# A change to a kernel

A Trainium2 kernel in raw Bass. Each change is traced through the code before it is run; then its result is given, and at the end why.

## The inputs

From the reference program:

~~~python
D_MODEL = 1024
BATCH = 1
SEQ = 1024
DEPTH = 1
DEC_BATCH = 8
DEC_SEQ = 1
PAST_LEN = 4096
PAGE_SIZE = 128
GLA_HEADS = 4
GLA_DK = 64
GLA_DV = 128
GLA_GATE_RANK = 16
GLA_GATE_TEMP = 16.0
GLA_CHUNK = 64
NSA_HEADS = 8
NSA_KV_HEADS = 2
NSA_GROUP = NSA_HEADS // NSA_KV_HEADS
NSA_HEAD_DIM = 64
CMP_LEN = 32
CMP_STRIDE = 16
CMP_HIDDEN = 128
SEL_BLOCK = 64
SEL_TOPK = 16
WINDOW = 512
NSA_QBLK = 64
D_FF = 4 * D_MODEL
EPS = 1e-6
NEG_SCORE = -1e9
FORCE_SCORE = 1e9
GLA_QK_W = GLA_HEADS * GLA_DK
GLA_V_W = GLA_HEADS * GLA_DV
NSA_Q_W = NSA_HEADS * NSA_HEAD_DIM
NSA_KV_W = NSA_KV_HEADS * NSA_HEAD_DIM
MIX_WIDTH = GLA_V_W + NSA_Q_W
IN_SIZES = (GLA_QK_W, GLA_QK_W, GLA_V_W, GLA_V_W, GLA_GATE_RANK, NSA_Q_W, 6 * NSA_KV_W, 3 * NSA_HEADS)
IN_WIDTH = 2 * GLA_QK_W + 2 * GLA_V_W + GLA_GATE_RANK + NSA_Q_W + 6 * NSA_KV_W + 3 * NSA_HEADS
kernel_name = 'hymba_gla_nsa_sandwich_decoder_step'
~~~

The reference program's inputs, by name, type and shape:

~~~text
x_prompt: float32 [1, 1024, 1024]
x_sample: float32 [8, 1, 1024]
cache_nsa_kv: float32 [1, 320, 128, 4, 2, 64]
state_nsa_win: float32 [1, 8, 512, 2, 2, 64]
state_gla: float32 [1, 8, 4, 64, 128]
page_table: int32 [8, 32]
norm_mix_pre: float32 [1, 1024]
norm_mix_post: float32 [1, 1024]
w_in: float32 [1, 1024, 2856]
w_gla_gate: float32 [1, 16, 256]
b_gla_gate: float32 [1, 256]
gla_norm: float32 [1, 128]
w_cmpk_1: float32 [1, 32, 64, 128]
pe_cmpk: float32 [1, 32, 64]
w_cmpk_2: float32 [1, 128, 64]
w_cmpv_1: float32 [1, 32, 64, 128]
pe_cmpv: float32 [1, 32, 64]
w_cmpv_2: float32 [1, 128, 64]
w_out: float32 [1, 1024, 1024]
norm_ffn_pre: float32 [1, 1024]
norm_ffn_post: float32 [1, 1024]
w_ff_up: float32 [1, 1024, 4096]
w_ff_down: float32 [1, 4096, 1024]
~~~

## The kernel

This version passes the check below. Parts that the changes do not touch are left out, as marked.

~~~python
from contextlib import ExitStack
import concourse.bass as bass
from concourse import mybir
FP32 = mybir.dt.float32
INT32 = mybir.dt.int32
ALU = mybir.AluOpType
ACT = mybir.ActivationFunctionType
AX = mybir.AxisListType
ds = bass.ds
D = 1024
T = 1024
B = 8
N = T + B
P = 128
KD = D // P
CH = N // 3
PAST = 4096
# ... lines 18 to 24 left out
CLEN, CSTR, CHID = 32, 16, 128
# ... lines 26 to 38 left out
NCS = (PAST + 1 - CLEN) // CSTR + 1
# ... lines 40 to 61 left out
    M.X = sb("X", [P, QT, D])
    M.hT = sb("hT", [P, KD, N])
    M.Zf = sb("Z", [P, 24 * N])
    M.Z = M.Zf[:, :].rearrange("p (a n) -> p a n", n=N)
    M.ring = sb("ring", [P, 4096])
    M.wt = M.ring[:, :].rearrange("p (s k c) -> p s k c", s=2, c=P)
    M.srow = sb("srow", [P, 4128])
    M.misc = sb("misc", [P, 2560])
    M.Xs = M.misc[0:B, 0:D]
    M.rows = M.srow[:, 0:2 * D].rearrange("p (a d) -> p a d", a=2)
    M.norm_steps = 0
    M.dense = None
    M.ident = sb("ident", [P, P])
    M.ones = sb("ones", [P, P])
    M.nw = sb("nw", [P, 2, KD])
    M.eps = sb("eps", [P, 1])
    M.one = sb("one", [P, 1])
    M.gn = sb("gn", [P, 1])
    M.bg = sb("bg", [P, 2])
    M.wg = sb("wg", [RANK, 256])
    M.gt = sb("gt", [P, QT, NGATE])
    M.sg = sb("sg", [B, 3, B])
    M.zs = sb("zs", [P, 22, B])
    M.pn = sb("pn", [1, 2 * H])
    M.pages = M.Z[:, Z_Q, 0:B * NPAGES].bitcast(INT32)
    M.idx = sb("idx", [P, B * 4], mybir.dt.uint32)
    M.pick = sb("pick", [P, 8], mybir.dt.uint32)
    M.PS = ctx.enter_context(nc.psum_tensor("PS", [P, 8, 512], FP32))
    M.wsm = M.Zf[:, 23 * N:23 * N + KD * (RANK + NGATE)].rearrange("p (k c) -> p k c", k=KD)
    M.mid_steps = 0
    M.sems = {}
# ... lines 93 to 96 left out
    M.sem = sem
    M.passing = []
    def sem_of_stage(name):
        M.sems[name] = nc.alloc_semaphore(name=name)
        M.passing.append(name)
        return M.sems[name]
    M.sem_of_stage = sem_of_stage
def end_of_stage(nc, M):
    nc.clear_and_free_semaphores([M.sems.pop(name) for name in M.passing])
    M.passing = []
# ... lines 107 to 146 left out
class Seven:
    def __init__(self, M, kinds, parts, sums, before=None):
# ... lines 149 to 152 left out
        self.last = self.opening = None
        self.s1, self.s2, self.s4 = (sums[:, i * 512:(i + 1) * 512].rearrange("p (k c) -> p k c", c=P) for i in range(3))
        self.base = dict(prod=0, act=0, dve=0, sums=0, load=[0, 0]) if before is None else before.end()
    def end(self):
        b, NP = self.base, len(self.kinds)
        return dict(prod=b["prod"] + 7 * NP, sums=b["sums"] + 4 * NP,
# ... lines 159 to 169 left out
    def wait_sums(self, eng, n, count):
        eng.wait_ge(self.sums_r, self.base["sums"] + 4 * n + count)
# ... lines 172 to 242 left out
        self.nc, self.M, self.use, self.front, self.back, self.early = nc, M, use, front, back, early
# ... lines 244 to 292 left out
        nc, M, n, t = self.nc, self.M, self.toks(i), self.order[i]
# ... lines 294 to 348 left out
def phase_norms(nc, M, A, O, block, norm, feed=None):
# ... lines 350 to 393 left out
    def _(pe):
        def turn_back(i):
# ... lines 396 to 407 left out
        for i in range(NT + PLAG):
            if front is not None and norm.early <= i < NT:
                norm.turn(pe, i)
            if back is not None and i >= PLAG:
                turn_back(i - PLAG)
# ... lines 413 to 415 left out
    def _(act):
        if use == 0:
            nc.scalar.activation(st[:, 1, NT - 1:NT], M.one[:, 0:1], ACT.Sqrt, scale=1.0)
        def diagonal(i):
# ... lines 420 to 423 left out
            nc.scalar.activation(diag[0:n, i % 2, 0:n], M.ident[0:n, 0:n], ACT.Copy, scale=st[0:n, 3, i:i + 1])\
# ... lines 425 to 486 left out
def sample_constants(M):
# ... lines 488 to 496 left out
    K.selr, K.cmpb, K.gsum = take(32), take(NCS), take(16, 16)
# ... lines 498 to 502 left out
    K.pm, K.c32, K.off, K.ptf = scratch[:, 177:178], scratch[:, 178:179], scratch[:, 179:180], scratch[:, 180:244]
    K.which = M.X[:, 7, 7972 - 7 * D:7980 - 7 * D]
    return K
def gate_seg(M, a, h, n=HN):
# ... lines 507 to 513 left out
def phase_project(nc, M, A, O):
# ... lines 515 to 527 left out
    M.pe = M.misc[:, 192:224].rearrange("p (v j) -> p v j", v=2)
    M.w2 = M.misc[:, 224:352].rearrange("p (v d) -> p v d", v=2)
    M.slope = M.misc[:, 608:616].rearrange("p (k g) -> p k g", k=KVH)
    M.qsc = M.misc[:, 616:620]
    M.nsl = M.misc[:, 620:628].rearrange("p (g k x) -> p g k x", g=G4, k=KVH)
    M.tri = M.misc[:, 628:756]
    M.eg = M.misc[:, 2400:2416].rearrange("p (b a) -> p b a", a=2)
    M.ends = M.misc[:, 2432:2464].rearrange("p (a c) -> p a c", a=2)
    M.state = Xf[:, 0:2048].rearrange("p (b a v) -> p b a v", b=B, a=2)
    M.w1 = M.ring[:, :].rearrange("p (v j f) -> p v j f", v=2, f=CHID)
# ... lines 538 to 569 left out
    with nc.Block() as block_:
        @block_.sync
        def _(sp):
            def store(t):
# ... lines 574 to 590 left out
            for n in range(2, NP):
                for t in in_slots(7 * (n - 2), 7 * (n - 1)):
                    store(t)
# ... lines 594 to 630 left out
        def _(pool):
# ... lines 632 to 641 left out
            def sample_numbers():
                for h in range(H):
                    pool.memset(M.slope[:, h // G4, h % G4:h % G4 + 1], 2.0 ** (-8.0 * (h + 1) / H)).then_inc(slr, 1)
                for r, pat, base, cm in ((K.post, [[1, 2], [0, 8], [4, 16]], 0, 0), (K.biasw, [[1, P]], 0, 0),
                                         (K.cmpb, [[CSTR, NCS]], CLEN - 1 - PAST, 0), (K.offrow, [[1, 4], [0, 8], [4, 4]], 0, 0),
# ... lines 647 to 723 left out
        def _(act):
            def kv_rows(t):
# ... lines 726 to 729 left out
                if s == 0:
# ... lines 731 to 733 left out
                    nc.scalar.activation(st[0:n, s, 0:512], M.PS[0:n, 4, :], ACT.Copy)
                    nc.scalar.activation(st[0:n, s, 512:768], M.PS[0:n, 5, 0:256], ACT.Copy).then_inc(rows[0], 1)
# ... lines 736 to 773 left out
            for n in range(NP):
                for e in range(7):
                    slot = 7 * n + e
                    if slot == 0:
                        act.wait_ge(small, 1)
                        for h in range(2):
                            nc.scalar.activation(M.Z[0:RANK + NGATE, Z_SM, h * HN:(h + 1) * HN]
                                                 .rearrange("p (c n) -> p c n", n=CW),
                                                 M.PS[64 * h:64 * h + RANK + NGATE, 4 + 2 * h:6 + 2 * h, 0:CW],
                                                 ACT.Copy).then_inc(smv, 1)
# ... lines 784 to 814 left out
                    if n < AT_Q:
                        nc.scalar.activation(out, bank_view(M, n, e), ACT.Copy).then_inc(st_.act, 1)
# ... lines 817 to 977 left out
def phase_mid(nc, M, A, O):
# ... lines 979 to 996 left out
    M.hb = M.misc[:, 604:606]
    M.kcT, M.vcp = M.misc[:, 0:NCP], M.misc[:, 64:64 + P]
# ... lines 999 to 1015 left out
    with nc.Block() as block:
# ... lines 1017 to 1076 left out
        def _(pe):
# ... lines 1078 to 1120 left out
            def outputs(t):
# ... lines 1122 to 1140 left out
            def turn_back(t):
# ... lines 1142 to 1174 left out
            for t in range(QT):
                if t >= 2:
                    turn_back(t - 2)
# ... lines 1178 to 1186 left out
                outputs(t)
            turn_back(QT - 2)
            pe.wait_ge(soe, 2)
            nc.tensor.matmul(M.PS[:, VT, 32:64], M.ones[:, :], sq32, start=True, stop=True).then_inc(so, 1)
            turn_back(QT - 1)
# ... lines 1192 to 1200 left out
        def _(act):
            def vk_new():
                act.wait_ge(vtd, 1)
                for a in range(2):
                    nc.scalar.activation(vr[a], M.PS[0:B, VT, 256 * a:256 * (a + 1)], ACT.Copy)
                nc.scalar.activation(kr, M.PS[0:B, KT, 0:256], ACT.Copy).then_inc(vke, 1)
            def vk(t):
# ... lines 1208 to 1210 left out
                nc.scalar.activation(vtk[:, t % 2], M.PS[:, VT, :].rearrange("p (a n) -> p a n", n=P), ACT.Copy)
                if t - 2 in CONV_AT:
                    v = CONV_AT.index(t - 2)
                    act.wait_ge(conv, v + 1)
                    nc.scalar.activation(hid[:, v, :, :].rearrange("p h n -> p (h n)"), M.PS[:, KT, 256:256 + 2 * NCP], ACT.Copy)
                    nc.scalar.activation(M.hb[:, v:v + 1], M.PS[:, KT, 256 + 2 * NCP:257 + 2 * NCP], ACT.Copy).then_inc(hbr, 1)
                nc.scalar.activation(kltk[:, t % 2], M.PS[:, KT, 0:256].rearrange("p (a n) -> p a n", n=P), ACT.Copy)\
                  .then_inc(vke, 1)
            def out(t):
# ... lines 1220 to 1222 left out
                nc.scalar.activation(Osb[:, t % 2].rearrange("p (q a) n -> p q (a n)", q=2), M.PS[:, OB:OB + 2, 0:256],
                                     ACT.Copy).then_inc(oev, 1)
# ... lines 1225 to 1235 left out
            for t in range(QT):
# ... lines 1237 to 1240 left out
                if t == QT - 1:
                    act.wait_ge(so, 1)
                    nc.scalar.activation(o32.rearrange("p (a q b) -> p q a b", a=2, q=2),
                                         M.PS[:, VT:VT + 2, 0:16].rearrange("p q (a b) -> p q a b", b=B), ACT.Copy)\
# ... lines 1245 to 1256 left out
            nc.scalar.activation(M.kcT, M.PS[:, OB, 0:NCP], ACT.Copy)
            nc.scalar.activation(M.vcp[0:NCP, :], M.PS[0:NCP, OB + 1, 0:P], ACT.Copy)
        @block.vector
        def _(dve):
# ... lines 1261 to 1294 left out
            def sums(t):
# ... lines 1296 to 1316 left out
            for t in range(QT):
# ... lines 1318 to 1326 left out
                sums(t)
# ... lines 1328 to 1370 left out
def phase_attend(nc, M, A, O, block):
    PW = T + RWIN + 64
    SEL0, WIN0, CMP0 = 0, T, T + RWIN
    CMP, SEL, WINB = 0, 1, 2
# ... lines 1375 to 1391 left out
    def chunks(n):
        qt, gp, j0, ls, lw = shape(n)
        out = [[(SEL, c // 512, c, min(512, ls - c))] for c in range(0, ls, 512)]
# ... lines 1395 to 1403 left out
    def pieces(n):
        qt, gp, j0, ls, lw = shape(n)
        return (SEL, SEL0, ls), (WINB, WIN0, lw), (CMP, CMP0, NCP)
    def tiles(n):
        qt, gp, j0, ls, lw = shape(n)
        return ([(SEL, SEL0 + c, P, c // P) for c in range(0, ls, P)]
# ... lines 1410 to 1417 left out
    M.all_groups, M.all_units, M.all_chunks = first_group[NSU], NSU, first_chunk[NSU]
# ... lines 1419 to 1471 left out
    def _(act):
        def exps(n, g, k):
# ... lines 1474 to 1483 left out
        def move(n, j):
# ... lines 1485 to 1488 left out
            nc.scalar.activation(ptile[gc % 4][0:w, :], M.PS[0:w, 4 + gc % 2, :], ACT.Copy).then_inc(moved[0], 1)
        def y_out(n):
            qt, gp = SU[n]
            act.wait_ge(pvg, first_group[n + 1])
            nc.scalar.activation(M.hT[:, 4 + 2 * gp:6 + 2 * gp, qt * P:(qt + 1) * P],
                                 M.PS[:, 6 + n % 2, 0:2 * P].rearrange("p (g n) -> p g n", g=2), ACT.Copy)\
              .then_inc(yev, 1)
        def weigh(n, g):
            m = 2 * n + g
            act.wait_ge(rcr, m + 1)
            for kvh, br, c, w in weighted(n, on_scalar=True):
                last = nc.scalar.activation(p_of(n, g, kvh)[:, c:c + w], p_of(n, g, kvh)[:, c:c + w], ACT.Copy,
                                            scale=rc[:, m % NSLOT, br, kvh:kvh + 1])
            last.then_inc(norma, 1)
        for n in range(-2, NSU):
            J = stages(n)
            for i in range(J):
# ... lines 1506 to 1512 left out
                for k in share(12, i, J):
                    if k < 6 and 0 <= n + 1 < NSU:
                        exps(n + 1, 1, k)
                    if k >= 6 and n + 2 < NSU:
                        exps(n + 2, 0, k - 6)
# ... lines 1518 to 1579 left out
    def _(pe):
# ... lines 1581 to 1611 left out
        def values(n, j):
# ... lines 1613 to 1623 left out
        for n in range(-2, NSU):
            J = stages(n)
            for i in range(J):
                for j in pair(n, i):
                    turn(n, j)
                for j in pair(n, i - 1):
                    values(n, j)
# ... lines 1631 to 1633 left out
            for j in pair(n, J - 1):
                values(n, j)
def phase_sample(nc, M, A, O, block_, norm):
    K, S = M.K, M.sem
    NG, NS, NPAIR, R, NT4 = 8, 4, B // 2, 16, 8
    EVENS, NODD = 128, NCS // 2
# ... lines 1640 to 1649 left out
    hid = M.srow[:, 512:512 + 4 * NCS].rearrange("p (v h n) -> p v h n", v=2, h=2)
# ... lines 1651 to 1653 left out
    kcT, kwT = Zf[:, 11008:11008 + NCS], Zf[:, 11264:11776]
    tab2 = M.srow[0:R, 3584:3844].rearrange("p (a j) -> p a j", a=NPAIR)
    tab1, pint, pflt = Zf[0:R, 10240:10305], Zf[0:R, 10308:10436].bitcast(INT32), Zf[0:R, 10436:10564]
    marks, places, pages_of = Zf[0:R, 10564:10629], Zf[0:R, 10632:10648], Zf[0:R, 10648:10664]
    tags, spread = Zf[0:R, 10664:10680], Zf[0:R, 10680:10744].rearrange("p (c s) -> p c s", c=4)
# ... lines 1659 to 1661 left out
    pcT = M.misc[:, 64:96].rearrange("p (n x) -> p n x", n=2)
    Sw = [M.misc[:, 352:481], M.misc[:, 606:735]]
    pc = M.misc[0:R, K.spare:K.spare + 256]
    imp = M.misc[0:R, K.spare + 256:K.spare + 256 + NSELS]
# ... lines 1666 to 1668 left out
    cmax, cneg, csum, crec, top, Mx = st[0:R, 28:29], st[0:R, 29:30], st[0:R, 30:31], st[0:R, 31:32], st[0:R, 32:40], st[0:2, 40:72]
    win = A["state_nsa_win"][0].rearrange("b (c p) w h d -> b w p c (h d)", p=P)
    def tail(p, at, n, rows=P):
        base = 20224 if p < NPAIR - 1 else 0
# ... lines 1673 to 1704 left out
    kwt, kwe, ws, wsv = S("kw_turned"), S("kw_moved"), S("win_scores"), S("win_scores_moved")
    epe, eact, edve = S("choice_on_tensor"), S("choice_on_scalar"), S("choice_on_vector")
# ... lines 1707 to 1712 left out
    CEX, PCV = range(1, 3)
    SNV, CMX, IMR, LST, PCG, IDX, SEL = range(1, 8)
# ... lines 1715 to 1718 left out
        return 6 * b + what
    def on_cmb(b, v, what):
        return 6 * b + 3 * v + what
    def choice_pe(p, what):
        return 5 * p + what
    def choice_act(p, what):
        return 2 * p + what
    def choice_dve(p, what):
        return 7 * p + what
    def on_pe(p, what):
        return 12 * p + what
    def on_act(p, what):
        return 8 * p + what
    def on_dve(p, what):
# ... lines 1733 to 1739 stand in the diff
    def sequences(tau, off):
        b = tau - off
        return b // 16 if b >= 0 and b % 16 == 0 and b // 16 < B else None
    def pairs(tau, off):
        b = sequences(tau, off)
        return b // 2 if b is not None and b % 2 == 1 else None
    def group(tau):
        b, i = divmod(tau, 16)
        return (b, i // 2) if i % 2 == 1 and b < B else None
    def mix_slot(s):
        n, i = divmod(s, 7)
        return n, st_mix.order(n)[i]
    def mix_bank(n, e):
        return 4 if e in (M5, M3) else bank_of(M, n, e)
# ... lines 1754 to 1760 left out
    def late_bank(p):
        return 5 if p < NPAIR - 1 else 7
# ... lines 1763 to 1765 left out
    def _(pool):
# ... lines 1767 to 1773 left out
        def pick(p, q):
            if q == 0:
                pool.wait_ge(edve, choice_dve(p, IDX))
# ... lines 1777 to 1788 left out
        pool.iota(tab2[:, :, 0:64].rearrange("p a (m e) -> p a m e", e=2), pattern=[[0, NPAIR], [2048, 32], [1025, 2]],
# ... lines 1790 to 1803 left out
        for tau in range(LAST):
            for q in range(4):
                if pairs(tau, PICK0 + 2 * q) is not None:
                    pick(pairs(tau, PICK0 + 2 * q), q)
# ... lines 1808 to 1811 left out
            for n in range(KD // 2):
                if tau == (136 if n == 0 else MIX0 + 12 + 14 * (n - 1)):
# ... lines 1814 to 1816 left out
    def _(sp):
        def window_rows(p):
            if p >= 1:
                sp.wait_ge(tpe, on_pe(p - 1, PV))
            if p == NPAIR - 1:
# ... lines 1822 to 1838 left out
            if kh == 0:
                gla = A["w_out"][0, 0:GH * DV].rearrange("(k p) c -> p k c", p=P)
                sp.dma_start(out_piece(i), gla[:, :, c]).then_inc(wol, 16)
                return
            nsa = A["w_out"][0, GH * DV:].rearrange("(q g d) c -> q d g c", q=KVH, d=HD)
            for q in range(KVH):
                sp.dma_start(out_piece(i)[q * HD:(q + 1) * HD], nsa[q, :, :, c]).then_inc(wol, 16)
        sp.wait_ge(S("pv_group"), M.all_groups)
        table = A["page_table"].rearrange("(a c) m -> c a m", c=2)
        window_keys(0)
        for b2 in range(2):
            sp.dma_start(pint[8 * b2:8 * b2 + 8, :].rearrange("p (a m) -> p a m", a=NPAIR),
                         table[b2:b2 + 1].to_broadcast([8, NPAIR, NPAGES])).then_inc(pgl, 16)
        for tau in range(LAST):
            if sequences(tau, 14) is not None and sequences(tau, 14) + 1 < B:
# ... lines 1854 to 1860 stand in the diff
                sp.wait_ge(xt, NG * B)
                mix_weights(sp, M, A, 0)
                sp.dma_start(M.hT[:, 4:8, 0:T], kept_rows(O)[:, 4:8, :]).then_inc(back, 16)
                mix_weights(sp, M, A, 1)
            if tau == 140:
                sp.wait_ge(conv, on_conv(B, 0))
                for i in range(2):
                    out_weights(i)
            for n in range(2, KD // 2):
# ... lines 1870 to 1876 stand in the diff
                mix_loads(sp, M, A)
    @block_.tensor
    def _(pe):
        def conv_piece(b, i):
            for m in range(3 * i, 3 * i + 3):
                what, j = ((VV, 0), (VV, 1), (UV, 0), (WV, 0), (UV, 1), (WV, 1))[m // 8], m % 8
                kind, v = what
                if j == 0:
                    if what == (VV, 0):
                        pe.wait_ge(xt, NG * b + 4)
                    if what == (UV, 0):
                        pe.wait_ge(xt, NG * b + 8)
                        pe.wait_ge(first, 2 * b + 1)
                    if what == (WV, 0):
# ... lines 1891 to 1899 left out
                r, e = j // 2, j % 2
                w = {VV: w1s[:, v, 1, j, :], UV: w1s[:, v, 0, j, :], WV: wab[v][:, j, :]}[kind]
                x = {VV: x2[0][:, r, v, :, e, :], UV: x2[1][:, r, v, :, e, :], WV: both_c[:, r, v, :, e, :]}[kind]
                last = nc.tensor.matmul(product(kind, v), w, x, start=(j == 0), stop=(j == 7))
                if j == 7:
                    last.then_inc(conv, 1)
        def window_keys(b):
            pe.wait_ge(wkl, 16 * (b + 1))
            if b >= 1:
                pe.wait_ge(kwe, b)
            for c in range(4):
                last = nc.tensor.transpose(M.PS[:, 2, c * P:(c + 1) * P], wK[:, c, :], M.ident[:, :])
            last.then_inc(kwt, 1)
        def window_scores(b):
# ... lines 1914 to 1921 stand in the diff
            last.then_inc(ws, 1)
        def compressed_keys(b):
            pe.wait_ge(gel, 4 * b + 2)
            if b >= 1:
                pe.wait_ge(vcv, b)
            for h in range(2):
                last = nc.tensor.matmul(M.PS[h * HD:(h + 1) * HD, 3, 0:NCS], M.w2[:, 0, :], hid[:, 0, h, :],
                                        start=True, stop=True)
            last.then_inc(kc, 1)
        def compressed_scores(b):
            pe.wait_ge(kcv, b + 1)
# ... lines 1933 to 1939 stand in the diff
            pe.wait_ge(kcv, b + 1)
            for n in range(2):
                w = min(P, NCS - n * P)
                for h in range(2):
                    last = nc.tensor.matmul(M.PS[0:w, 3, n * P + h * HD:n * P + (h + 1) * HD],
                                            hid[:, 1, h, n * P:n * P + w], M.w2[:, 1, :], start=True, stop=True)
            last.then_inc(vcd, 1)
        def new_scores(p):
            pe.wait_ge(csv, 2 * p + 1)
            for b2 in range(2):
                b = 2 * p + b2
                last = nc.tensor.matmul(M.PS[0:32, 7, 464:465], K.Qz[:, b, :], M.zs[:, Z_KV + 4:Z_KV + 5, b],
                                        start=(b2 == 0), stop=(b2 == 1))
            last.then_inc(epe, 1)
        def group_sum(p):
            pe.wait_ge(edve, choice_dve(p, IMR))
            nc.tensor.matmul(M.PS[0:R, 7, 256:320], K.gsum, imp[:, 0:64], start=True, stop=True).then_inc(epe, 1)
        def spread_places(p):
            pe.wait_ge(edve, choice_dve(p, LST))
            for c in range(4):
                last = nc.tensor.matmul(M.PS[32 * c:32 * c + 32, 7, 320:328], M.ident[0:R, 0:32],
                                        places[:, 8 * (c // 2):8 * (c // 2) + 8],
                                        start=True, stop=True)
            last.then_inc(epe, 1)
# ... lines 1964 to 1975 stand in the diff
            b2, half = divmod(q, 2)
            pe.wait_ge(joined, 4 * p + q + 1)
            if q == 0 and p >= 1:
                pe.wait_ge(tact, on_act(p - 1, OV))
            if q >= 1:
                pe.wait_ge(tact, on_act(p, q))
            for t in range(4):
                c = 4096 * b2 + 256 * (4 * half + t)
                last = nc.tensor.transpose(M.PS[:, 6, t * P:(t + 1) * P], Xf[:, c:c + P], M.ident[:, :])
            last.then_inc(tpe, 1)
        def block_products(p, b2):
            pe.wait_ge(tact, on_act(p, KM1 if b2 == 0 else KM3))
            if p >= 1:
                pe.wait_ge(tact, on_act(p - 1, YV))
            if p == NPAIR - 1:
                pe.wait_ge(eact, choice_act(p, PCV))
# ... lines 1992 to 1996 left out
        def turn_maxima(p):
            pe.wait_ge(tdve, on_dve(p, SSM))
            nc.tensor.transpose(M.PS[0:2, 6, 0:P], mm, M.ident[:, :]).then_inc(tpe, 1)
        def turn_back(p):
            pe.wait_ge(tdve, on_dve(p, NRP))
            nc.tensor.matmul(M.PS[:, late_bank(p), 498:500], maxima_row(p), M.ident[0:2, 0:2], start=True, stop=True).then_inc(tpe, 1)
        def sums(p):
            pe.wait_ge(tact, on_act(p, EX))
            nc.tensor.matmul(M.PS[:, late_bank(p), 496:498], K.cmat, lsum, start=True, stop=True).then_inc(tpe, 1)
        def turn_probs(p):
# ... lines 2007 to 2010 left out
        def values(p):
# ... lines 2012 to 2029 left out
        def outputs(p):
# ... lines 2031 to 2033 left out
            pe.wait_ge(eact, choice_act(p, PCV))
            Osb = branch_outputs(p).rearrange("p (b w x) -> p b w x", b=2, w=2)
            for b2 in range(2):
                b = 2 * p + b2
                y = M.PS[:, late_bank(p), 468 + H * b2:468 + H * (b2 + 1)]
                for n in range(2):
                    w = min(P, NCS - n * P)
                    nc.tensor.matmul(y, vc[0:w, b % 4, n, :], pcT[0:w, n, H * b2:H * (b2 + 1)], start=(n == 0), stop=False)
                for w in range(2):
                    last = nc.tensor.matmul(y, Osb[:, b2, w, :], SW[:, w, H * b2:H * (b2 + 1)], start=False, stop=(w == 1))
            last.then_inc(tpe, 1)
        def mix_piece(s, part):
            n, e = mix_slot(s)
            w = pair_slot(M, n)
            a, x = {M1: (block(w, 0, 0), X.h11), M2: (block(w, 0, 1), X.h21), M6: (st_mix.s2, X.t2),
                    M5: (st_mix.s1, X.t1), M7: (block(w, 1, 0), X.t3), M3: (st_mix.s4, X.h22),
                    M4: (block(w, 1, 1), X.t4)}[e]
            if part == 0:
                st_mix.wait_loaded(pe, n)
                if n == 0 and e == M1:
                    pe.wait_ge(cmb, on_cmb(B - 1, 1, 3))
                    pe.wait_ge(first, 2 * B)
                if n == 0 and e == M2:
                    pe.wait_ge(back, 16)
                    pe.wait_ge(kwe, B)
# ... lines 2059 to 2065 stand in the diff
                if e == M1 and n >= 1:
                    st_mix.wait_moved(pe, n - 1, M2)
                if e == M2 and n >= 1:
                    st_mix.wait_moved(pe, n - 1, M4)
                if e == M6:
                    st_mix.wait_moved(pe, n, M1)
                    st_mix.wait_sums(pe, n, 2)
                if e == M5:
                    if n >= 1:
                        st_mix.wait_moved(pe, n - 1, M3)
                    st_mix.wait_sums(pe, n, 1)
                if e == M7:
                    st_mix.wait_moved(pe, n, M6)
                    st_mix.wait_sums(pe, n, 3)
                if e == M3:
# ... lines 2081 to 2090 left out
        def new_rows_out():
            pe.wait_ge(tact, on_act(NPAIR - 1, YV))
            pe.wait_ge(wol, 16 * 6)
            for k in range(KD):
                new = M.hT[:, k, N - 32:N] if k < 4 else ynew[:, k - 4, :]
                for h in range(2):
                    last = nc.tensor.matmul(M.PS[32 * (k % 4):32 * (k % 4) + 32, 6 + h, :], new,
                                            out_piece(2 * (k // 4) + h)[:, k % 4, :], start=k < 4, stop=k >= 4,
                                            skip_group_check=True)
            last.then_inc(newp, 1)
        pe.wait_ge(S("y_moved"), M.all_units)
        for tau in range(LAST):
            b, i = divmod(tau - CONV, 16)
            if 0 <= b < B:
                conv_piece(b, i)
            for off, what in ((13, window_keys), (15, window_scores), (23, compressed_keys), (24, compressed_scores),
# ... lines 2107 to 2122 stand in the diff
            if tau == NEW_AT:
                new_rows_out()
            if tau == TURN_AT:
                norm.turn(pe, 0)
                pe.wait_ge(newm, 1)
                norm.turn(pe, 1)
            if 0 <= s < NMIX:
                mix_piece(s, part)
    @block_.scalar
    def _(act):
        def move_first(b, v):
            act.wait_ge(conv, on_conv(b, VV[v]))
            if b >= 1:
                act.wait_ge((kc, vcd)[v], b)
            w = product(VV, v)
            nc.scalar.activation(hid_half(v, 1), w[:, :, 1:EVENS], ACT.Copy)
            nc.scalar.activation(hid_half(v, 0), w, ACT.Copy).then_inc(first, 1)
# ... lines 2140 to 2143 left out
        def move_window_keys(b):
# ... lines 2145 to 2147 left out
            nc.scalar.activation(kwT, M.PS[:, 2, :], ACT.Copy).then_inc(kwe, 1)
        def move_compressed_keys(b):
            act.wait_ge(kc, b + 1)
            if b >= 1:
                act.wait_ge(cs, b)
            nc.scalar.activation(kcT, M.PS[:, 3, 0:NCS], ACT.Copy).then_inc(kcv, 1)
        def move_compressed_values(b):
            act.wait_ge(vcd, b + 1)
            if b >= 4:
                act.wait_ge(tpe, on_pe((b - 4) // 2, YT))
            for n in range(2):
                w = min(P, NCS - n * P)
                last = nc.scalar.activation(vc[0:w, b % 4, n, :], M.PS[0:w, 3, n * P:(n + 1) * P], ACT.Copy)
            last.then_inc(vcv, 1)
        def exp_compressed(p):
            act.wait_ge(edve, choice_dve(p, CMX))
            nc.scalar.activation(pc[:, 0:NCS], pc[:, 0:NCS], ACT.Exp, bias=cneg, accum_out=csum).then_inc(eact, 1)
        def move_compressed_probs(p):
# ... lines 2166 to 2174 stand in the diff
            if half == 0:
                act.wait_ge(newrow[b2], 32 * (p + 1))
            nc.scalar.activation(second_head_keys(b2, half, 0), second_head_keys(b2, half, 1), ACT.Copy).then_inc(joined, 1)
        def move_keys(p, q):
            act.wait_ge(tpe, on_pe(p, (KT0, KT1, KT2, KT3)[q]))
            if q >= 2:
                act.wait_ge(tpe, on_pe(p, SC0))
            elif p >= 1:
                act.wait_ge(tpe, on_pe(p - 1, SC1))
            nc.scalar.activation(keys_of(p)[:, 512 * (q % 2):512 * (q % 2 + 1)], M.PS[:, 6, :], ACT.Copy).then_inc(tact, 1)
        def exps(p):
            act.wait_ge(tdve, on_dve(p, NGR))
            nc.scalar.activation(block_scores(p), block_scores(p), ACT.Exp, bias=neg[:, 0:1], accum_out=lsum[:, 0:1])
            nc.scalar.activation(Sw[p % 2], Sw[p % 2], ACT.Exp, bias=neg[:, 1:2], accum_out=lsum[:, 1:2]).then_inc(tact, 1)
        def move_probs(p):
            act.wait_ge(tpe, on_pe(p, PTT))
            nc.scalar.activation(new_probs(p), M.PS[0:1, 6, 3 * P:3 * P + 32], ACT.Copy)
            nc.scalar.activation(turned_probs(p).rearrange("p k x -> p (k x)"), M.PS[:, 6, 0:3 * P], ACT.Copy)\
              .then_inc(tact, 1)
        def move_values(p):
            act.wait_ge(tpe, on_pe(p, PV))
            nc.scalar.activation(branch_outputs(p), M.PS[:, 6, :], ACT.Copy).then_inc(tact, 1)
        def store(p):
            act.wait_ge(tpe, on_pe(p, YT))
            if p == 0:
                act.wait_ge(zeroed, 1)
            for k in range(KVH):
                r = slice(k * HD, (k + 1) * HD)
                last = nc.scalar.activation(ynew[r, :, 24 + 2 * p:26 + 2 * p].rearrange("p g b -> p b g"),
                                            M.PS[r, late_bank(p), 468:468 + 2 * H].rearrange("p (b h) -> p b h", b=2)
                                            [:, :, k * G:(k + 1) * G], ACT.Copy)
            last.then_inc(tact, 1)
        for tau in range(LAST):
            for off, v, par in ((19, 0, 1), (22, 0, 0), (25, 1, 1), (27, 1, 0)):
                if sequences(tau, off) is not None:
                    gelu(sequences(tau, off), v, par)
            for off, v in ((14, 0), (17, 1)):
                if sequences(tau, off) is not None:
                    move_first(sequences(tau, off), v)
# ... lines 2214 to 2229 stand in the diff
                act.wait_ge(newp, 1)
                nc.scalar.activation(M.rows[:, 1, :].rearrange("p (h n) -> p h n", h=2), M.PS[:, 6:8, :], ACT.Copy)\
                  .then_inc(newm, 1)
            if tau == TURN_AT:
                for i in range(norm.early):
                    norm.square(act, i)
            s, part = divmod(tau - MIX0 - 2, 2)
            if 0 <= s < NMIX and part == 0:
                n, e = mix_slot(s)
                if e in st_mix.on_act(n):
                    st_mix.wait_product(act, n, e)
                    nc.scalar.activation(mix_halves(n, e), mix_view(n, e), ACT.Copy).then_inc(st_mix.act, 1)
    @block_.vector
    def _(dve):
# ... lines 2244 to 2264 left out
        def page_tables():
# ... lines 2266 to 2272 left out
            f = pflt.rearrange("p (a m e) -> p a m e", a=NPAIR, e=1).to_broadcast([R, NPAIR, NPAGES, 2])
# ... lines 2274 to 2284 left out
        def move_window_scores(b):
# ... lines 2286 to 2289 left out
            if b % 2 == 1:
                dve.wait_ge(wsv, b)
            nc.vector.tensor_tensor(Sw[p % 2][:, 0:P], M.PS[:, 4, 0:P], K.biasw if b % 2 == 0 else Sw[p % 2][:, 0:P],
                                    ALU.add).then_inc(wsv, 1)
        def move_compressed_scores(b):
# ... lines 2295 to 2300 left out
            nc.vector.tensor_tensor(pc[:, 0:NCS], M.PS[0:R, 7, 0:NCS], K.cmpb[0:R, :] if b % 2 == 0 else pc[:, 0:NCS],
                                    ALU.add).then_inc(csv, 1)
        def move_new_scores(p):
# ... lines 2304 to 2307 left out
            nc.vector.tensor_copy(Sw[p % 2][0:32, P:P + 1], M.PS[0:32, 7, 464:465]).then_inc(edve, 1)
        def max_compressed(p):
            dve.wait_ge(csv, 2 * p + 2)
            ch(nc.vector.reduce_max(cmax, pc[:, 0:NCS], AX.X))
            nc.vector.tensor_scalar_mul(cneg, cmax, -1.0).then_inc(edve, 1)
        def importance(p):
            dve.wait_ge(eact, choice_act(p, CEX))
            ch(nc.vector.reciprocal(crec, csum))
            ch(nc.vector.tensor_scalar(pc[:, 0:NCS], pc[:, 0:NCS], crec, None, ALU.mult))
            ch(nc.vector.reduce_sum(imp[:, 0:64], pc.rearrange("h (s n) -> h s n", n=4), AX.X))
            nc.vector.tensor_tensor(imp[:, 1:64], imp[:, 1:64], pc[:, 3:252:4], ALU.add).then_inc(edve, 1)
        def select(p):
            dve.wait_ge(epe, choice_pe(p, GS))
            ch(nc.vector.tensor_copy(imp[:, 0:64], M.PS[0:R, 7, 256:320]))
# ... lines 2322 to 2334 left out
            nc.vector.tensor_tensor(spread, tags.rearrange("p (c s) -> p c s", c=1).to_broadcast([R, 4, R]),
                                    M.ident[0:R, 0:13:4].rearrange("p (c s) -> p c s", s=1).to_broadcast([R, 4, R]),
                                    ALU.mult).then_inc(edve, 1)
            nc.vector.tensor_scalar(pc[:, 0:NCS], pc[:, 0:NCS], K.gcm[:, p:p + 1], None, ALU.mult).then_inc(edve, 1)
        def indices(p):
# ... lines 2340 to 2346 left out
            nc.vector.tensor_scalar(M.pick[:, 0:8], first16, 16.0, lane16, ALU.mult, ALU.add).then_inc(edve, 1)
        def place_bias(p):
            if p >= 1:
                dve.wait_ge(tpe, on_pe(p - 1, PTT))
            if p == NPAIR - 1:
# ... lines 2352 to 2357 left out
            last.then_inc(edve, 1)
        def score_maxima(p):
            dve.wait_ge(tpe, on_pe(p, SC1))
            dve.wait_ge(edve, choice_dve(p, SEL))
            dve.wait_ge(wsv, 2 * p + 2)
# ... lines 2363 to 2365 left out
        def maxima(p):
# ... lines 2367 to 2371 left out
        def negate(p):
            dve.wait_ge(tpe, on_pe(p, BK))
            nc.vector.tensor_copy(neg, M.PS[:, late_bank(p), 498:500]).then_inc(tdve, 1)
        def weights(p):
# ... lines 2376 to 2396 left out
        nc.vector.memset(pc[:, NCS:256], 0.0)
        for tau in range(LAST):
            if tau == 16:
                sum_taps()
            if tau == 18:
                page_tables()
            if group(tau) is not None and tau >= 8:
                turn_blocks(*group(tau))
            for off, c in ((12, 0), (13, 1), (14, 2), (16, 3)):
                if sequences(tau, off) is not None:
                    sum_blocks(sequences(tau, off), c)
            for off, what, v in ((19, odd_outputs, 0), (22, even_outputs, 0), (25, odd_outputs, 1), (27, even_outputs, 1)):
                if sequences(tau, off) is not None:
                    what(sequences(tau, off), v)
# ... lines 2411 to 2421 stand in the diff
                if tau == at:
                    mix_sum(i)
            s, part = divmod(tau - MIX0 - 2, 2)
            if 0 <= s < NMIX and part == 0:
                n, e = mix_slot(s)
                if e in st_mix.on_dve(n):
                    st_mix.wait_product(dve, n, e)
                    st_mix.wait_moved(dve, n, {M2: M1, M7: M5, M3: M6}[e])
                    nc.vector.tensor_tensor(mix_halves(n, e), mix_view(n, e), mix_halves(n, e), ALU.add)\
                      .then_inc(st_mix.dve, 1)
def mix_views(M):
    X = M.mix = Mem()
    X.st = M.dense = Seven(M, ["first"] * (KD // 2), [3] * (KD // 2), M.srow[:, 2048:3584], M.dense)
    X.st.last, X.st.opening = KD // 2 - 1, 0
# ... lines 2436 to 2454 left out
class Nested:
# ... lines 2456 to 2469 left out
    def __init__(self, M):
        self.M = M
# ... lines 2472 to 2474 left out
        self.last, self.relu = M.sem("nested_last"), M.sem("nested_relu")
# ... lines 2476 to 2491 left out
        sums = [M.misc[:, 512 * i:512 * (i + 1)] for i in (2, 3, 4, 0, 1)] + [Xf[:, a:a + 512] for a in (2048, 2560, 3072)]
        self.last_sums = [M.Zf[:, 14592 + 512 * i:15104 + 512 * i].rearrange("p (k c) -> p k c", k=2) for i in range(3)]
        self.wsum = [x.rearrange("p (k c) -> p k c", k=2) for x in sums]
        self.dsum = [M.srow[:, 1032 + 2 * HB * i:1032 + 2 * HB * (i + 1)].rearrange("p (k n) -> p k n", k=2) for i in range(6)]
        self.B = [M.Zf[:, 8256 + KQ * HN * i:8256 + KQ * HN * (i + 1)].rearrange("p (k n) -> p k n", n=HN) for i in range(2)]
# ... lines 2497 to 2517 left out
    def weights(self, n):
# ... lines 2519 to 2527 left out
    def bank(self, n, e):
        turn = 2 * (n // 2 % 2)
        return (turn if e in (M1, M6, M7, M4) else 2 - turn) + 4 * (1 - n % 2)
    def view(self, n, e):
        return self.M.PS[:, self.bank(n, e):self.bank(n, e) + 2, 0:HB]
# ... lines 2533 to 2581 left out
class Feed:
# ... lines 2583 to 2585 left out
        self.nc, self.M, self.N_, self.norm, self.hwr = nc, M, M.nested, norm, M.sem("hT_written")
# ... lines 2587 to 2623 left out
    def transform_weights(self, pool, g, what, p, second=False):
# ... lines 2625 to 2632 left out
    def weight_sum(self, pool, g, j, i):
        N_, n = self.N_, RNG * g + j
        x, at = N_.weights(n), 3 * n + i
# ... lines 2636 to 2649 left out
    def product(self, pe, n, e):
        N_, nc, M = self.N_, self.nc, self.M
        g, j = divmod(n, RNG)
        a, b = N_.weights(n), N_.data(n)
# ... lines 2654 to 2690 left out
        for k in range(2):
            for c in range(2):
                last = nc.tensor.matmul(M.PS[:, N_.bank(n, e) + c, 0:HB], x[:, k, c * P:(c + 1) * P], y[:, k, :],
                                        start=e in (M1, M2, M5) and k == 0, stop=k == 1, skip_group_check=True)
        last.then_inc(N_.prod, 1)
    def copy(self, act, n, e):
        N_ = self.N_
        N_.wait_product(act, n, e)
        self.nc.scalar.activation(N_.part(N_.u(1, 0), e), N_.view(n, e), ACT.Copy).then_inc(N_.act, 1)
# ... lines 2700 to 2848 left out
def phase_ffn(nc, M, A, O, block_, feed):
# ... lines 2850 to 2894 left out
    def _(pool):
        transform, whole, sums = feed.transform_weights, feed.whole, feed.weight_sums
        for g in range(ROUNDS):
            n = RNG * g
            if g >= 1:
                transform(pool, g, "IT A11", 0)
                sums(pool, g, 0)
# ... lines 2902 to 2909 left out
            sums(pool, g, 1)
# ... lines 2911 to 2914 left out
            sums(pool, g, 2)
            sums(pool, g, 3)
# ... lines 2917 to 2921 left out
            sums(pool, g, 4)
            sums(pool, g, 5)
            sums(pool, g, 6)
# ... lines 2925 to 2929 left out
            sums(pool, g, 7)
# ... lines 2931 to 2937 left out
            sums(pool, g, 8)
            sums(pool, g, 9)
            sums(pool, g, 10)
            N_.wait_chain(pool, n + 7)
            whole(pool, 5, 6, 0, ALU.subtract)
            sums(pool, g, 11)
            sums(pool, g, 12)
            sums(pool, g, 13)
# ... lines 2946 to 2957 left out
    def _(act):
        for g in range(ROUNDS):
# ... lines 2960 to 2968 left out
            if g == 0:
                act.wait_ge(hwr, 2 * (QT + 1))
                nothing = M.one[:, 0:1].rearrange("p (k x) -> p k x", x=1).to_broadcast([P, KQ, HN])
                for m, t in ((0, 0), (1, 1), (0, 1), (1, 0)):
                    nc.scalar.activation(N_.y(m, t), nothing, ACT.Copy, scale=0.0).then_inc(N_.zero, 1)
# ... lines 2974 to 3020 left out
    M = Mem()
# ... lines 3022 to 3024 left out
        M.packed = nc.dram_tensor("packed_rows", [pool_rows // 8, 8 * 2 * KVH * HD], FP32).ap()
        M.packed_blocks = nc.dram_tensor("packed_blocks", [pool_rows // 4, 4 * 2 * KVH * HD], FP32).ap()
# ... lines 3027 to 3032 left out
        M.nested = Nested(M)
# ... lines 3034 to 3061 left out
~~~

## The check

Each version is built for the chip and then run in the instruction-level simulator with its race detector on. The run must end, and the outputs must be finite and agree with the reference within bounds. A version can fail by a data race, a semaphore race, a deadlock, NaN or inf, wrong values, a read of memory that it has not written, or a refusal by the build. The simulator fills memory that was never written with NaN and refuses most reads of bytes that still belong to an earlier tile.

## Change 1, to the kernel above

~~~diff
--- before.py
+++ after.py
@@ -1733,7 +1733,7 @@
         return 4 * p + what
     def product(kind, v):
         return M.PS[:, v if kind is VV else int(kind is WV), 0:256].rearrange("p (h n) -> p h n", h=2)
-    CONV, MIX0, PICK0 = 11, 11 + 16 * B, 31
+    CONV, MIX0, PICK0 = 11, 11 + 16 * B, 36
     NMIX = 7 * (KD // 2)
     NEW_AT, TURN_AT = MIX0 + 2 * (NMIX - 2), MIX0 + 2 * (NMIX - 1)
     LAST = MIX0 + 2 * NMIX + 2
@@ -1854,7 +1854,7 @@
                 window_keys(sequences(tau, 14) + 1)
             if pairs(tau, 27) is not None:
                 window_rows(pairs(tau, 27))
-            for b2, off in ((0, 34), (1, 38)):
+            for b2, off in ((0, 39), (1, 43)):
                 if pairs(tau, off) is not None:
                     new_rows(pairs(tau, off), b2)
             if tau == 128:
@@ -1870,7 +1870,7 @@
                 if tau == MIX0 + 14 * (n - 1):
                     st_mix.wait_product(sp, n - 2, M4)
                     mix_weights(sp, M, A, n)
-            if tau == 16 * (B - 1) + 57:
+            if tau == 16 * (B - 1) + 60:
                 sp.wait_ge(tact, on_act(NPAIR - 1, YV))
                 for i in range(2, 4):
                     out_weights(i)
@@ -1914,8 +1914,6 @@
             pe.wait_ge(kwe, b + 1)
             if b >= 1:
                 pe.wait_ge(wsv, b)
-            if b >= 2 and b % 2 == 0:
-                pe.wait_ge(eact, choice_act(b // 2 - 1, PCV))
             for c in range(4):
                 last = nc.tensor.matmul(M.PS[32 * c:32 * c + 32, 4, 0:P], K.Qz[:, b, :], kwT[:, c * P:(c + 1) * P],
                                         start=True, stop=True)
@@ -1933,7 +1931,7 @@
             if b % 2 == 1:
                 pe.wait_ge(edve, choice_dve(b // 2, SNV))
             elif b >= 2:
-                pe.wait_ge(edve, choice_dve(b // 2 - 1, SEL))
+                pe.wait_ge(eact, choice_act(b // 2 - 1, PCV))
             nc.tensor.matmul(M.PS[0:32, 7, 0:NCS], K.Qz[:, b, :], kcT, start=True, stop=True).then_inc(cs, 1)
         def compressed_values(b):
             pe.wait_ge(gel, 4 * b + 4)
@@ -1964,12 +1962,10 @@
             nc.tensor.matmul(M.PS[:, 7, 328:392], M.ones[0:R, :], spread.rearrange("p c s -> p (c s)"),
                              start=True, stop=True).then_inc(epe, 1)
         def turn_compressed(p):
-            pe.wait_ge(edve, choice_dve(p, PCG if p < NPAIR - 1 else SEL))
-            pe.wait_ge(wsv, 2 * p + 2)
+            pe.wait_ge(edve, choice_dve(p, SEL))
             for n in range(2):
                 w = min(P, NCS - n * P)
-                bank = 4 if p < NPAIR - 1 else 7
-                last = nc.tensor.transpose(M.PS[0:w, bank, P + n * R:P + (n + 1) * R], pc[:, n * P:n * P + w],
+                last = nc.tensor.transpose(M.PS[0:w, 7, P + n * R:P + (n + 1) * R], pc[:, n * P:n * P + w],
                                            M.ident[0:R, 0:R])
             last.then_inc(epe, 1)
         def turn_blocks_keys(p, q):
@@ -2059,7 +2055,6 @@
                     pe.wait_ge(vcv, B)
                 if n == 0 and e == M5:
                     pe.wait_ge(wsv, B)
-                    pe.wait_ge(eact, choice_act(NPAIR - 2, PCV))
                     pe.wait_ge(tact, on_act(NPAIR - 2, YV))
                 if n == 0 and e in (M5, M6, M7, M4):
                     pe.wait_ge(X.hsum, {M5: 1, M6: 2, M7: 3, M4: 4}[e])
@@ -2107,16 +2102,16 @@
                               (28, compressed_values)):
                 if sequences(tau, off) is not None:
                     what(sequences(tau, off))
-            for off, what in ((10, new_scores), (27, group_sum), (30, spread_places), (30, turn_compressed)):
+            for off, what in ((10, new_scores), (27, group_sum), (35, spread_places), (37, turn_compressed)):
                 if pairs(tau, off) is not None:
                     what(pairs(tau, off))
-            for q, off in ((0, 40), (1, 41), (2, 44), (3, 45)):
+            for q, off in ((0, 44), (1, 45), (2, 48), (3, 49)):
                 if pairs(tau, off) is not None:
                     turn_blocks_keys(pairs(tau, off), q)
-            for b2, off in ((0, 43), (1, 47)):
+            for b2, off in ((0, 47), (1, 51)):
                 if pairs(tau, off) is not None:
                     block_products(pairs(tau, off), b2)
-            for off, what in ((48, turn_maxima), (49, turn_back), (51, sums), (51, turn_probs), (53, values), (55, outputs)):
+            for off, what in ((52, turn_maxima), (53, turn_back), (55, sums), (55, turn_probs), (57, values), (58, outputs)):
                 if pairs(tau, off) is not None:
                     what(pairs(tau, off))
             s, part = divmod(tau - MIX0, 2)
@@ -2166,9 +2161,8 @@
             act.wait_ge(epe, choice_pe(p, PCT))
             if p >= 1:
                 act.wait_ge(tpe, on_pe(p - 1, YT))
-            bank = 4 if p < NPAIR - 1 else 7
-            nc.scalar.activation(pcT[:, 0, :], M.PS[:, bank, P:P + R], ACT.Copy)
-            nc.scalar.activation(pcT[0:NCS - P, 1, :], M.PS[0:NCS - P, bank, P + R:P + 2 * R], ACT.Copy).then_inc(eact, 1)
+            nc.scalar.activation(pcT[:, 0, :], M.PS[:, 7, P:P + R], ACT.Copy)
+            nc.scalar.activation(pcT[0:NCS - P, 1, :], M.PS[0:NCS - P, 7, P + R:P + 2 * R], ACT.Copy).then_inc(eact, 1)
         def join_keys(p, q):
             b2, half = divmod(q, 2)
             act.wait_ge(picked[q], 32 * (p + 1))
@@ -2214,16 +2208,16 @@
             for off, what in ((13, move_window_keys), (23, move_compressed_keys), (28, move_compressed_values)):
                 if sequences(tau, off) is not None:
                     what(sequences(tau, off))
-            for off, what in ((24, exp_compressed), (30, move_compressed_probs)):
+            for off, what in ((24, exp_compressed), (37, move_compressed_probs)):
                 if pairs(tau, off) is not None:
                     what(pairs(tau, off))
-            for q, off in ((0, 38), (1, 39), (2, 42), (3, 43)):
+            for q, off in ((0, 42), (1, 43), (2, 46), (3, 47)):
                 if pairs(tau, off) is not None:
                     join_keys(pairs(tau, off), q)
-            for q, off in ((0, 40), (1, 41), (2, 44), (3, 45)):
+            for q, off in ((0, 44), (1, 45), (2, 48), (3, 49)):
                 if pairs(tau, off) is not None:
                     move_keys(pairs(tau, off), q)
-            for off, what in ((49, exps), (51, move_probs), (53, move_values), (55, store)):
+            for off, what in ((53, exps), (55, move_probs), (57, move_values), (58, store)):
                 if pairs(tau, off) is not None:
                     what(pairs(tau, off))
             if tau == NEW_AT + 1:
@@ -2411,11 +2405,11 @@
             for off, what in ((15, move_window_scores), (24, move_compressed_scores)):
                 if sequences(tau, off) is not None:
                     what(sequences(tau, off))
-            for off, what in ((10, move_new_scores), (24, max_compressed), (25, importance), (28, select), (30, indices),
-                              (30, place_bias)):
+            for off, what in ((10, move_new_scores), (24, max_compressed), (25, importance), (33, select), (35, indices),
+                              (35, place_bias)):
                 if pairs(tau, off) is not None:
                     what(pairs(tau, off))
-            for off, what in ((47, score_maxima), (48, maxima), (49, negate), (51, weights)):
+            for off, what in ((51, score_maxima), (52, maxima), (53, negate), (55, weights)):
                 if pairs(tau, off) is not None:
                     what(pairs(tau, off))
             for i, at in enumerate((129, 140, 142, 144)):
~~~

### Trace

1. The hunks, in order.
   - PICK0 goes from 31 to 36 (pool gathers).
   - `new_rows` offsets become 39/43 (SP, `newrow`).
   - The late `out_weights` moves from tau 169 to 172.
   - `window_scores` loses a PCV wait (bank 4).
   - Even `compressed_scores` waits PCV instead of SEL (bank 7).
   - `turn_compressed` drops the PCG/`wsv` waits, always waits SEL, and always writes bank 7, columns 128 to 160.
   - Mix M5 loses a PCV wait (bank 4).
   - The PE offsets move.
   - `move_compressed_probs` reads bank 7.
   - The ACT and DVE offsets move.

2. Timing base. `pairs(tau, off)` returns p when tau = 16(2p+1)+off = 32p+16+off. The new pair times, relative to 32p, are: new_scores 26, exp 40, importance 41, group_sum 43, select 49, spread/indices/place_bias 51, picks 52/54/56/58, turn_compressed and its move 53, `new_rows` 55/59, joins 58/59/62/63, key turns and moves 60/61/64/65, block products 63/67, outputs and store 74.

3. Are the counted semaphores still incremented in the order their numbers assume?
   - `epe` has five per pair: new_scores 26, group_sum 43, two in `spread_places` 51, the turn 53. The next pair begins at 32p+58.
   - `edve` has seven: SNV 26, CMX 40, IMR 41, LST and PCG 49, IDX and SEL 51. The next SNV is at 58.
   - `eact` has CEX 40 and PCV 53, and the next CEX is at 72.
   - `tpe` ends a pair at 74, and KT0 of the next pair is at 92.
   
   No pair overtakes another, so every threshold keeps its meaning.

4. Bank 7 before the turn: can PE write while DVE reads? The readers are `move_compressed_scores`, `move_new_scores` (column 464), `select` (256:320), and the readers of the `spread_places` results at 320:328 and 328:392. `pe.wait_ge(edve, choice_dve(p, SEL))` needs 7p+7, for p=0 the value 7, which place_bias raises. SNV, CMX (after `csv` 2p+2) and `select` precede it in the same counted chain, and `indices` reaches IDX before SEL. The printed reads are finished, so the columns written over are spent.

5. Bank 7 after the turn: can PE write while ACT reads `M.PS[:, 7, P:P + R]`? The next PE write there for p<3 is `compressed_scores(2p+2)`, at 16(2p+2)+24 = 32p+56, three turns later. Its new wait is `choice_act(b // 2 - 1, PCV)`: for b=2 that is 2·0+2 = 2, raised by the second copy. For b=4 it is 4, for b=6 it is 6. `new_scores(p+1)` at 32p+58 follows on the same PE queue after that wait. For p=3 no such sequence follows; `block_products` has `if p == NPAIR - 1: pe.wait_ge(eact, choice_act(p, PCV))`, ahead of the late users in bank 7. The Trainium skill's page on PSUM says any two engines in one bank and quadrant collide even on different columns; these waits separate them.

6. Does replacing SEL by PCV lose an order? PCV comes from ACT after `epe` PCT, and PCT comes from a transpose that waited SEL, so PCV implies SEL. `pc` is rewritten by DVE at `move_compressed_scores(2p+2)`, behind `cs`, which follows the PE read of `pc`. That order is kept.

7. Bank 4 without the removed waits. Window scores now have the bank to themselves until the mix: PE writes, DVE reads, and `wait_ge(wsv, b)` guards the reuse. M5 keeps `wait_ge(wsv, B)` and the YV wait of pair 2. The dropped PCV wait covered an ACT read that no longer takes place there. The dropped `wsv` wait in `turn_compressed` covered the DVE read of bank 4 against transposes that no longer write there.

8. Accumulation bits: the new transposes are single writes, and every other printed bank-7 group before them is complete or uses `start=True`. The page on PSUM gives its rule of two slots written as one 4-byte word for transposes of 1- or 2-byte elements, and these are 4-byte. Operands `pc` and `M.ident[0:R, 0:R]` are unchanged, with w = 128 and 127. Legal as before.

9. Could `pcT` be overwritten early? The move keeps `wait_ge(tpe, on_pe(p - 1, YT))`. YT(p-1) is issued at 32p+42, before 32p+53, so no cycle. `vc` has four slots: b=4 moves at tau 92 and waits YT(0) at 74; b=6 at 124 waits YT(1) at 106.

10. Can the later offsets deadlock a queue?
    - SP `window_rows(p)` at 32p+43 waits PV(p-1), issued by PE at 32p+41. The rows PV needs are sent at 32p+27 at the latest.
    - ACT move of q=2 at 64 needs SC0 from PE at 63, which needs the move at 61.
    - PE KT1 at 61 needs the ACT move at 60.
    - Maxima 52, back 53, negate 53, exps 53, sums 55, values 57 and outputs 58 (offsets) keep their chain. Outputs now come one turn after values instead of two; OV is an ACT move at 57, still earlier.

11. Last pair against the mix, MIX0 = 139. Pool picks fall at 148, 150, 152 and 154; before, all came before the pool's mix work at 151, and now two come after it. Could that work wait on something needing the late picks? Its lines are left out. Products of n=0 are issued by tau 152, while the first PE wait on a join of pair 3 is at 156. ACT joins pair 3 from 154, after its last n=0 move at 153. So no n=0 product depends on the late picks.

12. SP likewise: `mix_weights(2)` at 153 now precedes `new_rows(3,1)` at 155 and waits product (0, M4), which the previous step places ahead of any dependence on those rows. `mix_weights(3)` at 167 waits product (1, M4) at 166; its PE predecessors need rows already sent. `out_weights` at 172 waits YV(3), stored at 170. NEW_AT is 191 and LAST 197, so nothing falls off the loop.

13. DVE order at the end: `mix_sum` at 140, 142 and 144 now runs before select(3) at 145 and place_bias(3) at 147; before, select at 140 and place_bias at 142 came first. Could a mix sum land on `places`, `tags` or `spread` in Zf 10564 to 10744? The destinations in `mix_views` and the extra waits of `place_bias` for the last pair are left out, so no clash is shown and this remains the residual risk.

14. Pair 2 ends at 138, one turn before the mix starts, and its store reads bank 5. M5 keeps `wait_ge(tact, on_act(NPAIR - 2, YV))`. The full mix bank map is left out, and the printed semaphore is unchanged.

15. Weighing. No printed line gives a race, a cycle or a misread column. The riskiest new access is the ACT read of bank 7 before the next sequence's scores; the PCV wait in `compressed_scores` closes it, and `block_products` closes the last pair. The reordered mix sums are the only open doubt. The forecast is a pass.

Verdict before the run: it passes the check (chance of passing: 87 in 100).

### Result

The version passed the check. It also gave the right result on a Trainium2 chip.

## Why change 1 passed

A near version deadlocked:

~~~text
DeadlockException: Deadlock detected!
simulate(): machine quiescent with 5 timeline(s) still parked — deadlock:
  Core 0: PE waits for ACT, ACT waits for PE.
  Core 0: PE is stuck at I-7355 (EventSemaphore, just before kernel.py:2082): tail_on_scalar (Sem199) is 23 and must be >= 24. ACT I-8126 (Activation, kernel.py:2197) would add 1, but comes 4 instructions after I-8121, where ACT is stuck; 8 more instructions would add to it.
  Core 0: ACT is stuck at I-8121 (EventSemaphore, just before kernel.py:2155): vc_done (Sem236) is 7 and must be >= 8. PE I-7365 (Matmult, kernel.py:1942) would add 1, but comes 9 instructions after I-7355, where PE is stuck.
[cut]
~~~

From that version to this one (the hunks that bear on the fault; 4 others are left out):

~~~diff
--- before.py
+++ after.py
@@ -2103,14 +2103,14 @@
                 if sequences(tau, off) is not None:
                     what(sequences(tau, off))
-            for off, what in ((10, new_scores), (27, group_sum), (36, spread_places), (38, turn_compressed)):
+            for off, what in ((10, new_scores), (27, group_sum), (35, spread_places), (37, turn_compressed)):
                 if pairs(tau, off) is not None:
                     what(pairs(tau, off))
-            for q, off in ((0, 46), (1, 47), (2, 50), (3, 51)):
+            for q, off in ((0, 44), (1, 45), (2, 48), (3, 49)):
                 if pairs(tau, off) is not None:
                     turn_blocks_keys(pairs(tau, off), q)
-            for b2, off in ((0, 49), (1, 53)):
+            for b2, off in ((0, 47), (1, 51)):
                 if pairs(tau, off) is not None:
                     block_products(pairs(tau, off), b2)
-            for off, what in ((54, turn_maxima), (55, turn_back), (57, sums), (57, turn_probs), (59, values), (61, outputs)):
+            for off, what in ((52, turn_maxima), (53, turn_back), (55, sums), (55, turn_probs), (57, values), (58, outputs)):
                 if pairs(tau, off) is not None:
                     what(pairs(tau, off))
@@ -2209,14 +2209,14 @@
                 if sequences(tau, off) is not None:
                     what(sequences(tau, off))
-            for off, what in ((24, exp_compressed), (38, move_compressed_probs)):
+            for off, what in ((24, exp_compressed), (37, move_compressed_probs)):
                 if pairs(tau, off) is not None:
                     what(pairs(tau, off))
+            for q, off in ((0, 42), (1, 43), (2, 46), (3, 47)):
+                if pairs(tau, off) is not None:
+                    join_keys(pairs(tau, off), q)
             for q, off in ((0, 44), (1, 45), (2, 48), (3, 49)):
                 if pairs(tau, off) is not None:
-                    join_keys(pairs(tau, off), q)
-            for q, off in ((0, 46), (1, 47), (2, 50), (3, 51)):
-                if pairs(tau, off) is not None:
                     move_keys(pairs(tau, off), q)
-            for off, what in ((55, exps), (57, move_probs), (59, move_values), (61, store)):
+            for off, what in ((53, exps), (55, move_probs), (57, move_values), (58, store)):
                 if pairs(tau, off) is not None:
                     what(pairs(tau, off))
~~~

The easiest place to break is the end of pair 2 against the start of the mix. M5 of n=0 carries `pe.wait_ge(tact, on_act(NPAIR - 2, YV))`, and 8·2+8 = 24. The increment comes from `store(2)`, which first waits for `outputs(2)`.

The lines that keep it right are `(58, outputs)` and `(58, store)`. Both run at 64+16+58 = 138, before MIX0 = 139 and before the values move of sequence 7 at 112+28 = 140.

The near version has `(61, outputs)` and `(61, store)`, so 141. Its message has PE at `tail_on_scalar` 23 of 24, which fits all of pair 2 except the store. ACT is at `vc_done` 7 of 8, in `move_compressed_values(7)`. `compressed_values(7)` stands on PE at 140, behind the stuck wait, and so does `outputs(2)`; the store stands on ACT behind the 140 move. Each engine waits for work queued behind the other engine's wait, and the store that PE waits for also needs `outputs(2)`, behind PE's own wait.

M5 therefore likely takes the first mix slot, at 139; the order list is not printed.

The rule comes from the code and the message: a wait must not stand ahead, on its own engine, of the work its increment depends on. The near version on a chip: not run.

The trace in hindsight. The forecast was right. Step 14 holds the deciding margin, 138 against 139 with the YV wait kept, but it does not run the PE and ACT orders into a cycle; step 15 ranked the bank 7 read first.

Step 13 is false in part: "before, select at 140 and place_bias at 142 came first". The old `place_bias(3)` was at 96+16+30 = 142, so the `mix_sum` at 140 already ran before it. Only the sums at 142 and 144 came after it. The other turn numbers recount correctly where the printed lines fix them; 166 for M4 of n=1 in step 12 assumes that M4 takes the last slot, and the order list is not printed.

Steps 11, 13 and 14 touched left-out lines: pool mix work, mix sum destinations, the mix bank map. The pass settles those doubts for the checker, and the correct chip result shows no harm in that run.

To carry over. When a software-pipelined schedule is moved later, compute the turn of the last increment that the next phase waits for, and check on both engines that everything producing it is queued before that wait.
